# A change to a kernel

A Trainium2 kernel in raw Bass. Each change is traced through the code before it is run; then its result is given, and at the end why.

## The inputs

From the reference program:

~~~python
D_MODEL = 1024
BATCH = 1
SEQ = 1024
DEPTH = 1
DEC_BATCH = 8
DEC_SEQ = 4
PAST_LEN = 8192
PAGE_SIZE = 128
BRANCH_WIDTH = D_MODEL // 2
N_BRANCHES = 3
CONV_A_WIDTH = 31
CONV_A_GROUPS = 8
SGU_CHUNK = 128
SGU_HEADS = 8
CONV_C_WIDTH = 3
N_GROUPS = 4
EXPERTS_PER_GROUP = 8
N_EXPERTS = N_GROUPS * EXPERTS_PER_GROUP
TOP_K = 2
D_FF_EXPERT = D_MODEL // 2
MOE_BLOCK = 128
IN_COLS = 7 * BRANCH_WIDTH + N_BRANCHES * D_MODEL
EPS = 1e-6
kernel_name = "hybrid_conv_sgu_shortconv_hmoe_step"
_drawn_inputs = setup_inputs
def setup_inputs(seed: int = 0) -> dict:
    key = jax.random.key(seed)
    k = jax.random.split(key, 30)
    L, D, W, E, F = DEPTH, D_MODEL, BRANCH_WIDTH, N_EXPERTS, D_FF_EXPERT
    f32 = jnp.float32
    def nrm(i, shape, s):
        return jax.random.normal(k[i], shape, f32) * s
    return {
        "x_prompt": nrm(0, (BATCH, SEQ, D), 1.0),
        "x_sample": nrm(1, (DEC_BATCH, DEC_SEQ, D), 1.0),
        "c_prompt": nrm(2, (BATCH, D), 1.0),
        "c_sample": nrm(3, (DEC_BATCH, D), 1.0),
        "state_conv_a": nrm(4, (L, DEC_BATCH, CONV_A_WIDTH - 1, W), 0.5),
        "state_conv_c": nrm(5, (L, DEC_BATCH, CONV_C_WIDTH - 1, W), 1.0),
        "norm1_g": 1.0 + nrm(6, (L, D), 0.02),
        "norm2_g": 1.0 + nrm(7, (L, D), 0.02),
        "w_ada": nrm(8, (L, D, 6 * D), 0.3 * D ** -0.5),
        "b_ada": nrm(9, (L, 6 * D), 0.02),
        "w_in": nrm(10, (L, D, IN_COLS), D ** -0.5),
        "a_dw_w": nrm(11, (L, CONV_A_WIDTH, W), CONV_A_WIDTH ** -0.5),
        "a_dw_b": nrm(12, (L, W), 0.02),
        "a_norm_g": 1.0 + nrm(13, (L, W), 0.02),
        "a_norm_b": nrm(14, (L, W), 0.02),
        "b_norm_g": 1.0 + nrm(15, (L, W), 0.02),
        "b_norm_b": nrm(16, (L, W), 0.02),
        "b_spatial_w": nrm(17, (L, SGU_HEADS, SGU_CHUNK, SGU_CHUNK), SGU_CHUNK ** -0.5),
        "b_spatial_b": 1.0 + nrm(18, (L, SGU_HEADS, SGU_CHUNK), 0.02),
        "c_conv_w": nrm(19, (L, CONV_C_WIDTH, W), CONV_C_WIDTH ** -0.5),
        "w_branch": nrm(20, (L, N_BRANCHES, W, D), W ** -0.5),
        "w_out": nrm(21, (L, D, D), D ** -0.5),
        "w_router_g": nrm(22, (L, D, N_GROUPS), D ** -0.5),
        "b_router_g": nrm(23, (L, N_GROUPS), 0.01),
        "w_router_e": nrm(24, (L, D, E), D ** -0.5),
        "b_router_e": nrm(25, (L, E), 0.01),
        "w1": nrm(26, (L, E, D, F), D ** -0.5),
        "w3": nrm(27, (L, E, D, F), D ** -0.5),
        "w2": nrm(28, (L, E, F, D), F ** -0.5),
        "final_norm_g": 1.0 + nrm(29, (D,), 0.02),
    }
def setup_inputs(seed=0):
    import zlib
    import numpy as np
    out = dict(_drawn_inputs(seed))
    spreads = {}
    factors = {'norm2_g': 6.913,
     'a_dw_b': 8.0,
     'a_norm_g': 8.0,
     'a_norm_b': 8.0,
     'b_norm_g': 2.907,
     'b_norm_b': 2.8,
     'b_spatial_b': 8.0,
     'b_router_g': 8.0,
     'b_router_e': 8.0,
     'final_norm_g': 2.92}
    for name, (base, spread) in spreads.items():
        noise = np.random.default_rng([zlib.crc32(name.encode()), seed]).standard_normal(out[name].shape)
        drawn = base * np.exp(spread * noise) if base else spread * noise
        out[name] = __import__('jax').numpy.asarray(drawn.astype(out[name].dtype))
    for name, factor in factors.items():
        out[name] = (out[name] * factor).astype(out[name].dtype)
    return out
~~~

## The kernel

This version passes the check below. Parts that the changes do not touch are left out, as marked.

~~~python
import numpy as np
import concourse.bass as bass
from concourse import mybir
from contextlib import ExitStack
F32 = mybir.dt.float32
F32R = mybir.dt.float32r
BF16 = mybir.dt.bfloat16
I32 = mybir.dt.int32
U32 = mybir.dt.uint32
ALU = mybir.AluOpType
ACT = mybir.ActivationFunctionType
AX = mybir.AxisListType
P = 128
D = 1024
KD = D // P
W = D // 2
CW = W // P
SEQ, NS, TS = 1024, 8, 4
SMP = NS * TS
HALF = SEQ // 2
PT = HALF // P
TOK = SEQ + SMP
NT = 2 * PT + 1
KA, KC = 31, 3
HA, HC = KA - 1, KC - 1
# ... lines 26 to 29 left out
EPS = 1e-6
NB_A, NB_C, NB_B = 0, 2, 1
# ... lines 32 to 40 left out
GC0 = B0 + 2 * CW
GB0 = GC0 + 2 * KD
# ... lines 43 to 46 left out
AS, CS = HA + TS, HC + TS
NPAR = KA + KC + 3 + NS * HC
PAR_B, PAR_G, PAR_S, PAR_H = KA + KC, KA + KC + 1, KA + KC + 2, KA + KC + 3
# ... lines 50 to 53 left out
def build(nc, x_prompt, x_sample, c_prompt, c_sample, state_conv_a, state_conv_c, norm1_g, norm2_g,
# ... lines 55 to 59 left out
    with ctx:
        def sem(name):
            return ctx.enter_context(nc.semaphore(name))
# ... lines 63 to 74 left out
        def sb(name, shape, dt=F32):
            t, top[0] = at(name, shape, dt, top[0])
            return t
        TG = [HALF, HALF + SMP]
        TM = TG[1]
# ... lines 80 to 92 left out
        h_hi = sb("h_hi", [P, KD, TM], F32R)
        h_lo = sb("h_lo", [P, KD, TM], F32R)
# ... lines 95 to 99 left out
        act1_hi = sb("act1_hi", [P, CW, TM], F32R)
        act1_lo = sb("act1_lo", [P, CW, TM], F32R)
# ... lines 102 to 104 left out
        v_tok = sb("v_tok", [P, PT + 1, W])
# ... lines 106 to 110 left out
        a_in = sb("a_in", [P, CW, HA + HALF + NS * AS])
        conv = sb("conv", [P, CW, TM])
        xs = sb("xs", [P, 2, D])
        sig = sb("sig", [P, TM])
        chb = sb("chb", [P, TM])
        vT = sb("vT", [P, TM])
        g_at = top[0]
        gq = sb("gq", [P, TM])
        gt = sb("gt", [P, TM])
        htmp, _ = at("htmp", [P, KD, P], F32, g_at)
        ot = [sb(f"ot{s}", [P, TM]) for s in range(2)]
        p_in = sb("p_in", [P, HC + HALF + NS * CS])
        cv = sb("cv", [P, TM])
        a_tail = sb("a_tail", [P, CW, HA + SMP])
        p_tail = sb("p_tail", [P, CW, HC + SMP])
        p_hist = sb("p_hist", [P, CW, NS * HC])
        wsT = sb("wsT", [P, HEADS, P])
        wsS = sb("wsS", [SMP, HEADS, SMP])
        s_bias = sb("s_bias", [P, CW, P])
        bn_g = sb("bn_g", [P, W])
        bn_b = sb("bn_b", [P, W])
        parT = sb("parT", [P, CW, NPAR])
        n1T = sb("n1T", [P, KD])
        modT = sb("modT", [P, 3 * KD, 9])
        blk64 = sb("blk64", [P, P])
        blk2 = sb("blk2", [P, 2])
# ... lines 137 to 144 stand in the diff
        ny = sb("ny", [P, NT])
        nt_ = sb("nt_", [P, NT])
        r2y = sb("r2y", [P, NT])
        rw = sb("rw", [P, KD, NR])
        rb = sb("rb", [P, NR])
# ... lines 150 to 156 left out
        junk, _ = at("junk", [P, D], F32, act0_at)
# ... lines 158 to 167 left out
        hist, o = at("hist", [HA * TS, 2, W], F32, o)
# ... lines 169 to 190 left out
        yin, _ = at("yin", [P, 2, 2, D], F32, h_at)
# ... lines 192 to 241 left out
        z_free = [sem(f"z_free{s}") for s in range(2)]
        whi_ok, wlo_ok = sem("whi_ok"), sem("wlo_ok")
        item_mm = sem("item_mm")
        x_sq, x_n = sem("x_sq"), sem("x_n")
        hhi_ok, hlo_ok = sem("hhi_ok"), sem("hlo_ok")
        chi_ok, clo_ok = sem("chi_ok"), sem("clo_ok")
# ... lines 248 to 254 stand in the diff
        ot_ok = sem("ot_ok")
        xres_in = sem("xres_in")
        x1_sq = sem("x1_sq")
        ab_in = sem("ab_in")
        h2_ok, h2_out, x1_out = sem("h2_ok"), sem("h2_out"), sem("x1_out")
        st_out = sem("st_out")
        block = ctx.enter_context(nc.Block())
        H2 = TM // 2
        def zv(s, g):
            return z[s][:, 0, 0:HALF] if g == 0 else z[s][:, :, 0:H2]
        def tv(ap, g):
            return ap[:, 0:HALF] if g == 0 else ap[:, 0:TM].rearrange("p (b t) -> p b t", b=2)
        def chunk(t, i):
            return t[:, i, :] if isinstance(i, int) else \
                t[:, bass.ds(i, 1), :].rearrange("p o t -> p (o t)")
# ... lines 270 to 276 left out
        def seqs(ap):
            return ap.rearrange("p (n t) -> p n t", n=NS)
# ... lines 279 to 282 left out
        def slot_use(g, u):
            return NI // 2 * g + u
# ... lines 285 to 287 left out
        def use(s, *name):
            QFILL[name], QUSE[name] = (s, qn[s]), (s, qf[s])
            qn[s] += 1
            qf[s] += name[0] != "ada"
# ... lines 292 to 298 left out
        for t in range(PT):
            use(t % 2, "xT", 0, t)
        for g in range(2):
            if g:
                for i in range(PT):
                    use(0, "h2T", 0, i), use(1, "lg", 0, i)
            else:
                use_ada(range(4, 12))
            for i in range(CW):
                use(0, "vT", g, i)
            for t in range(PT + g):
# ... lines 310 to 321 stand in the diff
            use(0, "oT", g, 0), use(1, "oT", g, 1)
            if g == 0:
                use(0, "xT", 1, PT)
            for n in range(2, KD):
                use(n % 2, "oT", g, n)
        for i in range(PT + 1):
            use(0, "h2T", 1, i), use(1, "lg", 1, i)
        use(0, "rank"), use(1, "cnt"), use(1, "pos"), use(1, "list")
        def q_wait_free(pe, *name, more=0):
            s, n = QUSE[name]
            if n:
                pe.wait_ge(q_free[s], n + more)
            return s
        def q_wait_ready(eng, *name, more=0):
            s, n = QFILL[name]
            eng.wait_ge(q_ready[s], n + 1 + more)
            return s
        def q_wait_read(eng, *name, more=0):
            s, n = QUSE[name]
            eng.wait_ge(q_free[s], n + 1 + more)
# ... lines 342 to 345 left out
        def tiles(g):
            return [(t, P) for t in range(PT)] + ([(PT, SMP)] if g else [])
# ... lines 348 to 350 left out
        XT = [(g, t, rows) for g in range(2) for t, rows in tiles(g)]
        XN = {(g, t): n for n, (g, t, _) in enumerate(XT)}
        XUSE = {(g, t): sum(1 for gg, tt, _ in XT[:n] if tt % 2 == t % 2) for n, (g, t, _) in enumerate(XT)}
# ... lines 354 to 368 left out
        def dense_done(eng):
# ... lines 370 to 373 left out
            q_wait_read(eng, "lg", 1, PT)
# ... lines 375 to 660 left out
        def moe_vector(dve):
            def tt(out, a, b, op):
                return dve.tensor_tensor(out, a, b, op)
            def rsqrt(y, v, t):
                dve.drain()
                dve.tensor_scalar(y.bitcast(I32), v.bitcast(I32), 1, None, ALU.logical_shift_right)
                dve.drain()
                dve.tensor_scalar(y.bitcast(I32), y.bitcast(I32), -1, MAGIC, ALU.mult, ALU.add)
                for _ in range(3):
                    dve.drain()
                    tt(t, y, y, ALU.mult)
                    dve.drain()
                    dve.scalar_tensor_tensor(t, v, -0.5, t, ALU.mult, ALU.mult)
                    dve.drain()
                    last = dve.scalar_tensor_tensor(y, t, 1.5, y, ALU.add, ALU.mult)
                return last
# ... lines 677 to 827 left out
        def _(sp):
# ... lines 829 to 874 left out
        def _(pool):
            def x_load(g, t):
                s, rows = t % 2, dict(tiles(g))[t]
                if XUSE[g, t]:
                    gl, tl, _ = [k for k in XT if k[1] % 2 == s][XUSE[g, t] - 1]
                    q_wait_ready(pool, "xT", gl, tl)
                pool.dma_start(xs[0:rows, s, :], x_rows(g, t)).then_inc(x_in[s], 16)
# ... lines 882 to 898 left out
            pool.memset(a_in[:, :, 0:HA], 0.0).then_inc(consts, 1)
# ... lines 900 to 941 left out
            for j in range(12):
                pool.wait_ge(modr_ok, j + 1)
                pool.dma_start(mod_dram[:, j * 512:(j + 1) * 512], modr[:, j % 2, :]).then_inc(mod_out[j % 2], 16)
                if j == 3:
# ... lines 946 to 949 left out
                    for n in range(NS):
                        pool.dma_start(wsS[n * TS:(n + 1) * TS, :, n * TS:(n + 1) * TS],
                                       wsT[0:TS, :, 0:TS]).then_inc(bd_in, 16)
            def tail_out(g, t, rows):
                r0 = t * P + g * PT * P
                pool.dma_start(x1_dram[bass.ds(r0, rows), :], chunk(xres, t)[0:rows, :]).then_inc(x1_out, 16)
# ... lines 956 to 962 stand in the diff
                    pool.dma_start(new_a_sample[0, :, 0:HA - TS, :], state_conv_a[0, :, TS:HA, :]).then_inc(st_out, 16)
                    q_wait_read(pool, "stA")
                    q_wait_read(pool, "stC")
                    pool.dma_start(new_a_prompt[0, 0], xs[0:HA, 0, 0:W]).then_inc(st_out, 16)
                    pool.dma_start(new_c_prompt[0, 0], xs[0:HC, 1, 0:W]).then_inc(st_out, 16)
                    for n in range(NS):
                        pool.dma_start(new_a_sample[0, n, HA - TS:HA, :], xs[n * TS:(n + 1) * TS, 0, W:D]).then_inc(st_out, 16)
                        pool.dma_start(new_c_sample[0, n], xs[n * TS + TS - HC:(n + 1) * TS, 1, W:D]).then_inc(st_out, 16)
                    pool.wait_ge(v_out, 16)
                pool.wait_ge(blo_ok, CW * (g + 1))
                for t, rows in tiles(g):
# ... lines 974 to 982 left out
                q_wait_read(pool, "oT", g, KD - 1)
# ... lines 984 to 988 left out
            for off, buf in ((3, B2), (4, A2)):
                for n in range(NS):
                    pool.dma_start(buf[n * TS:(n + 1) * TS, :],
                                   mod_dram[1 + n:2 + n, off * D:(off + 1) * D].to_broadcast([TS, D])).then_inc(ab_in, 16)
# ... lines 993 to 995 left out
        def _(act):
            act.dma_start(crow[0:1, :], c_prompt).then_inc(c_in, 16)
            act.dma_start(crow[1:9, :], c_sample).then_inc(c_in, 16)
            def par(dst, src):
# ... lines 1000 to 1021 left out
            def x_square(g, t):
# ... lines 1023 to 1026 left out
                if n:
                    act.wait_ge(x_sq, n)
                act.activation(conv_flat[0:rows, 0:D], xs[0:rows, t % 2, :], ACT.Square,
                               accum_out=ssq[0:rows, n:n + 1]).then_inc(x_sq, 1)
            def h_round(g, t):
                rows = dict(tiles(g))[t]
                q_wait_read(act, "xT", g, t)
                if g and t == 0:
                    act.wait_ge(item_mm, item_no(0, O0 // 2, 0))
                act.activation(h_hi[:, :, t * P:t * P + rows], htmp[:, :, 0:rows], ACT.Copy).then_inc(hhi_ok, 1)
            def w_round(g, u, s, kn=KD):
                act.wait_ge(w_in_sem[s], slot_use(g, u) * 16 + 16)
# ... lines 1039 to 1043 left out
            s = q_wait_ready(act, "par")
            act.activation(parT[:], q[s][:, 0, 0:CW * 64].rearrange("p (c n) -> p c n", n=64)[:, :, 0:NPAR],
                           ACT.Copy).then_inc(q_free[s], 1)
            s = q_wait_ready(act, "n1")
            act.activation(n1T[:], q[s][:, 0, 0:KD], ACT.Copy).then_inc(q_free[s], 1)
            s = q_wait_ready(act, "hist")
# ... lines 1050 to 1054 left out
            s = q_wait_ready(act, "ws")
# ... lines 1056 to 1058 left out
            act.activation(p_hist[:], parT[:, :, PAR_H:NPAR], ACT.Copy).then_inc(aux_ok, 1)
# ... lines 1060 to 1065 left out
            def tail_squares(g):
                q_wait_read(act, "oT", g, KD - 1)
                if g:
                    q_wait_read(act, "lg", 0, PT - 1)
# ... lines 1070 to 1074 left out
            def tail_tile(g, t, rows=P):
                s = q_wait_ready(act, "h2T", g, 0, more=t)
                act.activation(h2T[:, :, 0:rows], q[s][:, :, :].rearrange("p b (k t) -> p (b k) t", t=P)[:, :, 0:rows],
                               ACT.Copy).then_inc(q_free[s], 1)
            for g in range(2):
                T = TG[g]
                def a_chunk(i):
                    act.wait_ge(item_mm, item_no(g, i, 0) + 1)
                    if g or first(i):
                        act.wait_ge(z_free[1], slot_use(g, i))
                    act.activation(tv(sig, g), zv(0, g), ACT.Sigmoid).then_inc(z_free[0], 1)
# ... lines 1086 to 1094 left out
                def c_chunk(i, u, s0):
                    for k in range(3):
                        uk, s = u + (s0 + k) // 2, (s0 + k) % 2
                        if k == 0:
                            act.wait_ge(item_mm, item_no(g, uk, s) + 1)
                            act.activation(tv(chb, g), zv(s, g), ACT.Copy).then_inc(z_free[s], 1)
                        w_round(g, uk + 1, s)
                        if k == 2:
                            act.wait_ge(z_free[s], slot_use(g, uk) + 1)
                            act.activation(chunk(act0_hi, i)[:, 0:T], cv[:, 0:T], ACT.Copy).then_inc(chi_ok, 1)
                if g == 0:
                    q_wait_ready(act, "ada", 11)
# ... lines 1107 to 1111 left out
                def b_item(i, s):
# ... lines 1113 to 1115 left out
                    act.wait_ge(z_free[1 - s], slot_use(g, u) + s)
# ... lines 1117 to 1119 left out
                def b_chunk(i, kn=KD):
                    b_item(i, 0)
                    w_round(g, i + (B0 // 2 + 1), 0)
                    b_item(i, 1)
                    w_round(g, i + (B0 // 2 + 1), 1, kn)
                    s = q_wait_ready(act, "vT", g, 0, more=i)
                    if g:
                        act.activation(v_tok[0:SMP, PT, bass.ds(i * P, P)], q[s][0:SMP, 1, 0:P], ACT.Copy)
                    act.activation(v_tok[:, 0:PT, bass.ds(i * P, P)],
                                   q[s][:, 0, :].rearrange("p (t c) -> p t c", c=P), ACT.Copy).then_inc(q_free[s], 1)
# ... lines 1130 to 1134 left out
                def gate(n0, i, k0=KD, k1=CW):
                    u = i + n0 // 2
                    act.wait_ge(item_mm, item_no(g, u, 0) + 1)
                    act.wait_ge(z_free[1], slot_use(g, u))
                    act.activation(tv(sig, g), zv(0, g), ACT.Sigmoid).then_inc(z_free[0], 1)
                    if k0:
                        w_round(g, u + 1, 0, k0)
                        w_round(g, u + 1, 1, k1)
                with act.Fori(0, KD) as i:
                    gate(GC0, i)
                if g == 0:
                    for s in range(2):
                        act.wait_ge(mod_out[s], 16 * 6)
                else:
                    act.wait_ge(h2_out, 16 * PT)
                    q_wait_read(act, "lg", 0, PT - 1)
                act.wait_ge(bb_ok, PT + g * (PT + 1))
                for c in range(CW):
                    act.activation(act1_hi[:, c, 0:T], u_sb[:, c, 0:T], ACT.Copy).then_inc(bhi_ok, 1)
                if g:
                    for k, rows in ((0, HA), (1, HC)):
                        s = q_wait_ready(act, ("stA", "stC")[k])
                        act.activation(xs[0:rows, k, 0:W], q[s][0:rows, 0, :], ACT.Copy)
                        act.activation(xs[0:SMP, k, W:D], q[s][0:SMP, 1, :], ACT.Copy).then_inc(q_free[s], 1)
                def squares(cs):
                    for c in cs:
                        q_wait_read(act, "mu", g, c)
                        act.activation(a_in[:, c, 0:T], conv[:, c, 0:T], ACT.Square).then_inc(asq_ok, 1)
                def silus(cs):
                    for c in cs:
                        n = CW * g + c
                        q_wait_read(act, "bc", g, c)
                        if n:
                            act.wait_ge(af_ok, n)
                        gain, shift = parT[:, c, PAR_G:PAR_G + 1], parT[:, c, PAR_S:PAR_S + 1]
                        act.activation(gq[:, 0:T], conv[:, c, 0:T], ACT.Sigmoid, bias=shift, scale=gain)
# ... lines 1171 to 1184 stand in the diff
                    act.wait_ge(alo_ok, CW)
                    x_square(1, 0)
                    x_square(1, 1)
                gate(GA0, KD - 1, None)
                def out_item(j, s, ready=None):
                    u = j + O0 // 2
                    act.wait_ge(item_mm, item_no(g, u, s) + 1)
                    if first(j) or g:
                        if isinstance(j, int):
                            q_wait_ready(act, "oT", g if j else 0, 2 * j - 2 + s if j else KD - 2 + s)
                        else:
                            q_wait_ready(act, "oT", g, 2 + s, more=j - 2)
# ... lines 1197 to 1201 left out
                    last.then_inc(ot_ok if g else z_free[s], 1)
# ... lines 1203 to 1228 left out
        def _(dve):
            def tt(out, a, b, op):
                return dve.tensor_tensor(out, a, b, op)
            def rsqrt(y, v, t):
                dve.drain()
                dve.tensor_scalar(y.bitcast(I32), v.bitcast(I32), 1, None, ALU.logical_shift_right)
                dve.drain()
                dve.tensor_scalar(y.bitcast(I32), y.bitcast(I32), -1, MAGIC, ALU.mult, ALU.add)
                for _ in range(3):
                    dve.drain()
                    tt(t, y, y, ALU.mult)
                    dve.drain()
                    dve.scalar_tensor_tensor(t, v, -0.5, t, ALU.mult, ALU.mult)
                    dve.drain()
                    last = dve.scalar_tensor_tensor(y, t, 1.5, y, ALU.add, ALU.mult)
                return last
            def w_low(g, u, s, kn=KD):
                dve.wait_ge(whi_ok, split_no(g, u, s) + 1)
                tt(w_lo[s][:, 0:kn, :], w_raw[s][:, 0:kn, :], w_hi[s][:, 0:kn, :].bitcast(F32),
                   ALU.subtract).then_inc(wlo_ok, 1)
            def x_norm(g, t):
                n, rows = XN[g, t], dict(tiles(g))[t]
                dve.wait_ge(x_sq, n + 1)
# ... lines 1252 to 1257 left out
            def x_mod(g, t):
                rows = dict(tiles(g))[t]
                dve.drain()
                s = q_wait_ready(dve, "xT", g, t)
# ... lines 1262 to 1315 left out
            def conv_taps(g, c, k, first_tap=False):
                src = chunk(a_in, c)
                wt = parT[:, c, k:k + 1] if isinstance(k, int) else parT[:, c, bass.ds(k, 1)]
                parts = [(conv[:, c, 0:HALF], src[:, bass.ds(k, HALF)])]
                if g:
                    parts.append((seqs(conv[:, c, HALF:TM]),
                                  src[:, HA + HALF:].rearrange("p (n t) -> p n t", t=AS)[:, :, bass.ds(k, TS)]))
                dve.drain()
                for out, x in parts:
                    if first_tap:
                        last = dve.tensor_scalar(out, x, wt, parT[:, c, PAR_B:PAR_B + 1], ALU.mult, ALU.add)
                    else:
                        last = dve.scalar_tensor_tensor(out, x, wt, out, ALU.mult, ALU.add)
                return last
# ... lines 1330 to 1338 left out
            def tail_logits(g, t, rows=P):
# ... lines 1340 to 1342 left out
                tt(dst, q[s][0:rows, 0, 0:NR], rb[0:rows, :], ALU.add).then_inc(q_free[s], 1)
            def tail_start(g):
                nt = PT + g
# ... lines 1346 to 1351 left out
            for g in range(2):
                T = TG[g]
                def a_chunk(i):
                    w_low(g, i + 1, 0)
                    s = 1
                    dve.wait_ge(z_free[0], slot_use(g, i) + 1)
# ... lines 1358 to 1363 left out
                    last.then_inc(z_free[1], 1)
# ... lines 1365 to 1370 left out
                if g == 0:
                    dve.wait_ge(consts, N_CONST)
                    q_wait_read(dve, "hist")
# ... lines 1374 to 1389 left out
                def c_chunk(i, u, s0, taps):
# ... lines 1391 to 1398 left out
                    dve.wait_ge(z_free[sh], slot_use(g, uh) + 1)
# ... lines 1400 to 1404 left out
                    last.then_inc(z_free[sc], 1)
# ... lines 1406 to 1411 left out
                    for k in range(KC):
                        dve.drain()
                        wt = parT[:, i, KA + k:KA + k + 1] if isinstance(i, int) else \
                            parT[:, bass.ds(i, 1), KA + k:KA + k + 1].rearrange("p a b -> p (a b)")
                        parts = [(cv[:, 0:HALF], p_in[:, k:k + HALF])]
# ... lines 1417 to 1424 left out
                    for k in taps[len(taps) // 2:]:
                        conv_taps(g, 0, k)
                    dve.drain()
                    dve.wait_ge(item_mm, item_no(g, ub, sb_) + 1)
                    tt(tv(cv, g), zv(sb_, g), tv(cv, g), ALU.mult).then_inc(z_free[sb_], 1)
                    w_low(g, ub + 1, sb_)
                    n = i + CW * g
                    dve.wait_ge(chi_ok, n + 1)
                    tt(chunk(act0_lo, i)[:, 0:T], cv[:, 0:T], chunk(act0_hi, i)[:, 0:T].bitcast(F32),
                       ALU.subtract).then_inc(clo_ok, 1)
                conv_taps(g, 0, 0, True)
# ... lines 1436 to 1442 stand in the diff
                    dve.wait_ge(gq_ok, n + 1)
                    dve.tensor_scalar(gt[:, 0:T], gq[:, 0:T], GELU1, GELU0, ALU.mult, ALU.add)
                    dve.drain()
                    tt(tv(gt, g), tv(gt, g), zv(s, g), ALU.mult).then_inc(gt_ok, 1)
                    dst = vT
                    if s == 0:
                        if first(i):
                            q_wait_ready(dve, "vT", g, 0, more=i - 1)
                        out = tv(vT, g)
                    else:
                        out = tv(chunk(u_sb, i), g)
                    dve.wait_ge(gs_ok, n + 1)
                    tt(out, tv(gq, g), zv(s, g), ALU.mult).then_inc(z_free[s], 1)
# ... lines 1456 to 1474 stand in the diff
                        w_low(g, u + 1, 0, k0)
                    dve.wait_ge(z_free[0], slot_use(g, u) + 1)
                    dve.wait_ge(item_mm, item_no(g, u, 1) + 1)
                    m = chunk(macc, i)
                    if b == NB_C:
                        tt(tv(m, g), zv(1, g), tv(sig, g), ALU.mult).then_inc(z_free[1], 1)
                    else:
                        tt(tv(chb, g), zv(1, g), tv(sig, g), ALU.mult).then_inc(z_free[1], 1)
                        dve.drain()
                        last = tt(m[:, 0:T], m[:, 0:T], chb[:, 0:T], ALU.add)
                        if b == NB_A:
# ... lines 1486 to 1505 stand in the diff
                    src = q[s][:, 0, 0:CW * rows].rearrange("p (c t) -> p c t", t=rows)
                    ut = u_sb[:, :, t * P:t * P + rows]
                    dve.drain()
                    if rows == P:
                        tt(tmp, src, s_bias[:], ALU.add).then_inc(q_free[s], 1)
                    else:
                        for c in range(CW):
                            last = tt(seqs(tmp[:, c, :]), seqs(src[:, c, :]),
                                      s_bias[:, c:c + 1, 0:TS].to_broadcast([P, NS, TS]), ALU.add)
# ... lines 1515 to 1535 stand in the diff
                if g:
                    spatial(PT, SMP)
                for c in range(CW):
                    dve.wait_ge(bhi_ok, CW * g + c + 1)
                    tt(act1_lo[:, c, 0:T], u_sb[:, c, 0:T], act1_hi[:, c, 0:T].bitcast(F32), ALU.subtract).then_inc(blo_ok, 1)
                def parts_of(c, s):
                    p = [(conv[:, c, 0:HALF], q[s][:, 0, :])]
                    return p + [(conv[:, c, HALF:TM], q[s][:, 1, 0:SMP])] if g else p
                def centre(cs):
                    for c in cs:
                        s = q_wait_ready(dve, "mu", g, c)
                        for x, m in parts_of(c, s):
                            last = tt(x, x, m, ALU.subtract)
# ... lines 1549 to 1555 stand in the diff
                        last = dve.tensor_scalar(rs_v[0:rows, cc, t, :], src[0:rows, cc, t, :], EPS, None, ALU.add)
                    last.then_inc(q_free[s], 1)
                    a, b, c = (x[:, cc, :, :].rearrange("p c t j -> p (c t j)") for x in (rs_y, rs_v, rs_t))
                    rsqrt(a, b, c).then_inc(rs_ok, 1)
                def normed(c):
                    s = q_wait_ready(dve, "bc", g, c)
# ... lines 1562 to 1564 left out
                def silus(cs):
                    normed(cs[0])
                    for c in cs:
                        n = CW * g + c
                        if c + 1 in cs:
                            normed(c + 1)
                        dve.wait_ge(ay_ok, n + 1)
# ... lines 1572 to 1594 stand in the diff
                    x_norm(1, 0)
                    x_norm(1, 1)
                gated(NB_A, GA0, KD - 1, None)
                def out_smp(j, s):
                    if not g:
# ... lines 1600 to 1603 left out
                    tt(seqs(ot[s][:, HALF:TM]), seqs(zsample(s)), g1.unsqueeze(2).to_broadcast([P, NS, TS]),
                       ALU.mult).then_inc(z_free[s], 1)
                def out_add(j, s):
                    if isinstance(j, int):
                        q_wait_ready(dve, "oT", g, 2 * j + s)
                    else:
                        q_wait_ready(dve, "oT", g, 2 + s, more=j - 1)
# ... lines 1611 to 1615 left out
                    tt(x, q[s][:, 0, :].rearrange("p (t c) -> p t c", c=P), x, ALU.add).then_inc(q_free[s], 1)
# ... lines 1617 to 1656 left out
        def _(pe):
# ... lines 1658 to 1666 left out
            s = q_wait_free(pe, "hist")
# ... lines 1668 to 1672 left out
            s = q_wait_free(pe, "ws")
# ... lines 1674 to 1676 left out
            s = q_wait_free(pe, "sic")
# ... lines 1678 to 1681 left out
            q_wait_read(pe, "sic")
# ... lines 1683 to 1706 left out
            def item(g, u, s, hi, lo, kn=KD):
                pe.wait_ge(wlo_ok, split_no(g, u, s) + 1)
                if g or first(u):
                    pe.wait_ge(z_free[s], slot_use(g, u))
                for b, t0, t1 in halves(g):
                    for k in range(kn):
                        out = z[s][:, b, 0:t1 - t0]
                        pe.matmul(out, w_hi[s][:, k, :], hi[:, k, t0:t1], start=(k == 0), stop=False)
                        pe.matmul(out, w_hi[s][:, k, :], lo[:, k, t0:t1], start=False, stop=False)
                        last = pe.matmul(out, w_lo[s][:, k, :], hi[:, k, t0:t1], start=False, stop=(k == kn - 1))
                last.then_inc(item_mm, 1)
# ... lines 1718 to 1724 left out
            def logits(g, t, rows=P):
                q_wait_read(pe, "h2T", g, 0, more=t)
# ... lines 1727 to 1731 left out
            for g in range(2):
                T = TG[g]
                pe.wait_ge(hlo_ok, PT + g * (PT + 1))
# ... lines 1735 to 1747 left out
                if g == 0:
                    for j in range(4, 12):
                        if j == 4:
                            q_wait_free(pe, "ada", 4)
# ... lines 1752 to 1756 left out
                def v_chunk(i):
# ... lines 1758 to 1761 left out
                    pe.wait_ge(z_free[0], slot_use(g, i + B0 // 2) + 1)
# ... lines 1763 to 1767 left out
                def pairs(n0, lo, hi_, xh, xl):
                    if hi_ == lo + 1:
                        item(g, lo + n0 // 2, 0, h_hi, h_lo)
                        item(g, lo + n0 // 2, 1, xh, xl, CW)
                        return
                    with pe.Fori(lo, hi_) as i:
                        item(g, i + n0 // 2, 0, h_hi, h_lo)
                        item(g, i + n0 // 2, 1, xh, xl, CW)
                pe.wait_ge(clo_ok, CW * (g + 1))
                pairs(GC0, 0, PT, act0_hi, act0_lo)
                def spatial(t, rows=P):
                    s = q_wait_free(pe, "sp", g, t)
                    pe.wait_ge(vn_ok, PT + g * (PT + 1))
                    if t == PT:
                        pe.wait_ge(bd_in, 16 * NS)
                    for h in range(HEADS):
                        ws = wsT[:, h, :] if t < PT else wsS[:, h, :]
                        last = pe.matmul(q[s][64 * (h % 2):64 * (h % 2) + 64, 0, (h // 2) * rows:(h // 2 + 1) * rows],
                                         v_tok[0:rows, t, 64 * h:64 * h + 64], ws, start=True, stop=True)
                    last.then_inc(q_ready[s], 1)
                spatial(0)
                for i in range(PT, KD):
                    if i - PT + 1 < PT:
                        spatial(i - PT + 1)
                    elif g:
                        spatial(PT, SMP)
                    pairs(GC0, i, i + 1, act0_hi, act0_lo)
                if g:
                    for name, src, n in (("stA", a_tail, HA), ("stC", p_tail, HC)):
                        s = q_wait_free(pe, name)
                        for c in range(CW):
# ... lines 1799 to 1842 stand in the diff
                pairs(GA0, 1, KD, act0_hi, act0_lo)
                def out_item(j, s):
                    u = j + O0 // 2
                    pe.wait_ge(w_in_sem[s], slot_use(g, u) * 16 + 16)
                    pe.wait_ge(z_free[s], slot_use(g, u))
# ... lines 1848 to 1852 left out
                def out_transpose(j, s):
                    if isinstance(j, int):
                        q_wait_free(pe, "oT", g, 2 * j + s)
                    else:
                        pe.wait_ge(q_free[s], QUSE["oT", g, 2 + s][1] + (j - 1))
                    pe.wait_ge(z_free[s], slot_use(g, j + O0 // 2) + 1)
# ... lines 1859 to 1892 left out
def kernel(**inputs):
# ... lines 1894 to 1897 left out
    for name in _INS:
        a = np.ascontiguousarray(inputs[name])
        arrays[f"in_{name}_dram"] = a
        args.append(nc.dram_tensor(f"in_{name}_dram", a.shape, mybir.dt.from_np(a.dtype), kind="ExternalInput").ap())
    for i, shape in enumerate(_OUTS):
        args.append(nc.dram_tensor(f"out_{i}_dram", shape, F32, kind="ExternalOutput").ap())
# ... lines 1904 to 1906 left out
~~~

## The check

Each version is built for the chip and then run in the instruction-level simulator with its race detector on. The run must end, and the outputs must be finite and agree with the reference within bounds. A version can fail by a data race, a semaphore race, a deadlock, NaN or inf, wrong values, a read of memory that it has not written, or a refusal by the build. The simulator fills memory that was never written with NaN and refuses most reads of bytes that still belong to an earlier tile. The race detector takes semaphore waits and drains, with what follows from them, as order. Queue order serves between TensorE's matmuls and transposes, except in the row-tile case below; on another engine it does not order a compute instruction's write after an earlier compute instruction's read, whatever the distance. It also counts as data races, when nothing orders them, two engines on one PSUM bank and 32-partition quadrant, reads included; two matmuls from different row tiles of one tiling mode into one bank and quadrant; and two Pool instructions in which different Q7 cores both read or both write the same 16 partitions, the cores being counted from each operand's start partition. A wait on an engine's compute instruction covers its earlier compute instructions. Most reads of SBUF or PSUM bytes last written under another tensor's name are refused, padding included.

## Change 1, to the kernel above

~~~diff
--- before.py
+++ after.py
@@ -137,8 +137,8 @@
         rs_v = sb("rs_v", [P, CW, PT + 1, 2])
         rs_y = sb("rs_y", [P, CW, PT + 1, 2])
         rs_t = sb("rs_t", [P, CW, PT + 1, 2])
-        bn6 = sb("bn6", [P, 6])
-        mv = sb("mv", [P, 2])
+        bn6 = sb("bn6", [P, PT + 1, 6])
+        mv = sb("mv", [P, PT + 1, 2])
         ssq = sb("ssq", [P, NT])
         ssq2 = sb("ssq2", [P, NT])
         nv = sb("nv", [P, NT])
@@ -248,7 +248,7 @@
         gt_ok, gs_ok, gq_ok = sem("gt_ok"), sem("gs_ok"), sem("gq_ok")
         vT_ok, vn_ok, v_out = sem("vT_ok"), sem("vn_ok"), sem("v_out")
         bb_ok, bhi_ok, blo_ok = sem("bb_ok"), sem("bhi_ok"), sem("blo_ok")
-        cnv_ok = sem("cnv_ok")
+        cnv_ok, cnvp_ok = sem("cnv_ok"), sem("cnvp_ok")
         asq_ok, rs_ok, ay_ok, af_ok, ahi_ok, alo_ok = (
             sem(n) for n in ("asq_ok", "rs_ok", "ay_ok", "af_ok", "ahi_ok", "alo_ok"))
         macc_ok = sem("macc_ok")
@@ -310,12 +310,11 @@
                 use(t % 2, "sp", g, t)
             if g:
                 use(0, "stA"), use(1, "stC")
-            for c in range(3):
+            for c in range(CW):
                 use(c % 2, "mu", g, c)
-            use(1, "var", g, 0)
-            for c in range(3):
+            use(1, "var", g)
+            for c in range(CW):
                 use(c % 2, "bc", g, c)
-            use(0, "mu", g, 3), use(1, "var", g, 3), use(0, "bc", g, 3)
             if g == 0:
                 for t in range(PT):
                     use(t % 2, "xT", 1, t)
@@ -956,7 +955,30 @@
                 n_ = before_wait(pool, PT * g + t + 1)
                 pool.wait_ge(h2_ok, n_)
                 pool.dma_start(h2_dram[bass.ds(r0, rows), :], h2s[0:rows, :]).then_inc(h2_out, 16)
+            def conv_taps(g):
+                q_wait_read(pool, "par")
+                q_wait_read(pool, "hist")
+                pool.wait_ge(z_free[1], slot_use(g, CW - 1) + 1)
+                pool.wait_ge(x_sq, (PT, 2 * PT + 1)[g])
+                if g:
+                    pool.wait_ge(alo_ok, CW)
+                for k in range(KA):
+                    for c in (2, 3):
+                        wt = parT[:, c, k:k + 1]
+                        parts = [(conv[:, c, 0:HALF], a_in[:, c, k:k + HALF])]
+                        if g:
+                            parts.append((seqs(conv[:, c, HALF:TM]),
+                                          a_in[:, c, HA + HALF:].rearrange("p (n t) -> p n t", t=AS)[:, :, k:k + TS]))
+                        for out, x in parts:
+                            if k == 0:
+                                last = pool.tensor_scalar(out, x, wt, parT[:, c, PAR_B:PAR_B + 1], ALU.mult, ALU.add)
+                            else:
+                                last = pool.scalar_tensor_tensor(out, x, wt, out, ALU.mult, ALU.add)
+                    if k == KA - 1:
+                        last.then_inc(cnvp_ok, 1)
+                    pool.drain()
             for g in range(2):
+                conv_taps(g)
                 if g == 1:
                     pool.wait_ge(vn_ok, 2 * PT + 1)
                     pool.dma_start(new_v_sample[0].rearrange("n t c -> (n t) c"), v_tok[0:SMP, PT, :]).then_inc(v_out, 16)
@@ -1171,14 +1193,13 @@
                         act.activation(gt[:, 0:T], conv[:, c, 0:T], ACT.Identity, bias=shift, scale=gain).then_inc(ay_ok, 1)
                         act.wait_ge(af_ok, n + 1)
                         act.activation(act0_hi[:, c, 0:T], conv[:, c, 0:T], ACT.Copy).then_inc(ahi_ok, 1)
-                squares(range(3))
+                squares(range(CW))
                 gate(GB0, 0)
-                silus(range(3))
-                with act.Fori(1, KD - 1) as i:
+                silus([0, 1])
+                gate(GB0, 1)
+                silus([2, 3])
+                with act.Fori(2, KD) as i:
                     gate(GB0, i)
-                squares([3])
-                gate(GB0, KD - 1)
-                silus([3])
                 with act.Fori(0, KD - 1) as i:
                     gate(GA0, i)
                 if g == 0:
@@ -1436,7 +1457,6 @@
                 with dve.Fori(0, CW // 2) as i:
                     c_chunk(i * 2, i * 3 + C0 // 2, 0, [i * 15 + (1 + k) for k in range(8)])
                     c_chunk(i * 2 + 1, i * 3 + (C0 // 2 + 1), 1, [i * 15 + (9 + k) for k in range(7)])
-                cnv = [CW * g]
                 def b_item(i, s):
                     n = i * 2 + (2 * CW * g + s)
                     u = i + B0 // 2
@@ -1456,19 +1476,19 @@
                 def b_chunk(i, taps, kn=KD):
                     b_item(i, 0)
                     w_low(g, i + (B0 // 2 + 1), 0)
-                    for k in taps[:4]:
+                    for k in taps[:1]:
                         conv_taps(g, 1, k)
                     b_item(i, 1)
                     w_low(g, i + (B0 // 2 + 1), 1, kn)
-                    for k in taps[4:]:
+                    for k in taps[1:]:
                         conv_taps(g, 1, k)
                 if g:
                     dve.wait_ge(x1_out, 16 * PT)
                 conv_taps(g, 1, 0, True)
-                b_chunk(0, range(1, 9))
+                b_chunk(0, range(1, 3))
                 with dve.Fori(1, CW - 1) as i:
-                    b_chunk(i, [i * 8 + (k + 1) for k in range(8)])
-                b_chunk(CW - 1, range(25, 31), CW)
+                    b_chunk(i, [i * 2 + (k + 1) for k in range(2)])
+                b_chunk(CW - 1, range(7, 9), CW)
                 def gated(b, n0, i, k0=KD, k1=CW):
                     u = i + n0 // 2
                     if k0:
@@ -1486,20 +1506,27 @@
                             last.then_inc(macc_ok, 1)
                     if k0:
                         w_low(g, u + 1, 1, k1)
-                def v_norm(t, rows=P):
-                    v = chunk(v_tok, t)[0:rows, :]
-                    dve.bn_stats(bn6[0:rows, :], v)
+                def v_stats():
+                    nt = PT + g
+                    for t, rows in tiles(g):
+                        dve.bn_stats(bn6[0:rows, t, :], v_tok[0:rows, t, :])
                     dve.drain()
-                    dve.bn_aggr(mv[0:rows, :], bn6[0:rows, :])
+                    for t, rows in tiles(g):
+                        dve.bn_aggr(mv[0:rows, t, :], bn6[0:rows, t, :])
                     dve.drain()
-                    dve.tensor_scalar(nv[0:rows, 0:1], mv[0:rows, 1:2], EPS, None, ALU.add)
-                    rsqrt(ny[0:rows, 0:1], nv[0:rows, 0:1], nt_[0:rows, 0:1])
+                    dve.tensor_scalar(nv[:, 0:nt], mv[:, 0:nt, 1:2].rearrange("p t o -> p (t o)"), EPS, None, ALU.add)
+                    rsqrt(ny[:, 0:nt], nv[:, 0:nt], nt_[:, 0:nt])
+                def v_norm(ts):
+                    vs = [(t, r, v_tok[0:r, t, :]) for t, r in tiles(g) if t in ts]
                     dve.drain()
-                    dve.tensor_scalar(v, v, mv[0:rows, 0:1], ny[0:rows, 0:1], ALU.subtract, ALU.mult)
+                    for t, r, v in vs:
+                        dve.tensor_scalar(v, v, mv[0:r, t, 0:1], ny[0:r, t:t + 1], ALU.subtract, ALU.mult)
                     dve.drain()
-                    tt(v, v, bn_g[0:rows, :], ALU.mult)
+                    for t, r, v in vs:
+                        tt(v, v, bn_g[0:r, :], ALU.mult)
                     dve.drain()
-                    tt(v, v, bn_b[0:rows, :], ALU.add).then_inc(vn_ok, 1)
+                    for t, r, v in vs:
+                        tt(v, v, bn_b[0:r, :], ALU.add).then_inc(vn_ok, 1)
                 def spatial(t, rows=P):
                     s = q_wait_ready(dve, "sp", g, t)
                     tmp = gt[:, 0:CW * rows].rearrange("p (c t) -> p c t", t=rows)
@@ -1515,21 +1542,21 @@
                         last.then_inc(q_free[s], 1)
                     dve.drain()
                     tt(ut, tmp, ut, ALU.mult).then_inc(bb_ok, 1)
-                conv_taps(g, 2, 0, True)
                 q_wait_read(dve, "vT", g, CW - 1)
-                if g:
-                    v_norm(PT, SMP)
-                with dve.Fori(0, PT) as i:
+                k = 9
+                for i in range(KD):
                     gated(NB_C, GC0, i)
-                    v_norm(i)
-                    for k in range(3):
-                        conv_taps(g, 2, i * 3 + (1 + k))
-                k = 1 + 3 * PT
-                for i in range(PT, KD):
-                    gated(NB_C, GC0, i)
-                    spatial(i - PT)
-                    for _ in range(4 if i < KD - 2 else 5):
-                        last = conv_taps(g, 2, k)
+                    if i == 0:
+                        v_stats()
+                    elif i < 3:
+                        v_norm((2 * i - 2, 2 * i - 1))
+                    elif i == 3:
+                        if g:
+                            v_norm((PT,))
+                    else:
+                        spatial(i - PT)
+                    for _ in range((2, 2, 2, 4, 3, 3, 3, 3)[i]):
+                        last = conv_taps(g, 1, k)
                         k += 1
                 assert k == KA
                 last.then_inc(cnv_ok, 1)
@@ -1549,7 +1576,7 @@
                         last.then_inc(q_free[s], 1)
                 def inverse(cs):
                     c0, n = cs[0], len(cs)
-                    s = q_wait_ready(dve, "var", g, c0)
+                    s = q_wait_ready(dve, "var", g)
                     src = q[s][:, 0, 0:CW * (PT + 1) * 2].rearrange("p (c t j) -> p c t j", c=CW, j=2)
                     cc = slice(c0, c0 + n)
                     for t, rows in tiles(g):
@@ -1572,23 +1599,14 @@
                         tt(conv[:, c, 0:T], gq[:, 0:T], gt[:, 0:T], ALU.mult).then_inc(af_ok, 1)
                         dve.wait_ge(ahi_ok, n + 1)
                         tt(act0_lo[:, c, 0:T], conv[:, c, 0:T], act0_hi[:, c, 0:T].bitcast(F32), ALU.subtract).then_inc(alo_ok, 1)
-                centre(range(3))
-                conv_taps(g, 3, 0, True)
+                centre(range(CW))
                 gated(NB_B, GB0, 0)
-                inverse(range(3))
-                silus(range(3))
-                with dve.Fori(1, KD - 2) as i:
+                inverse(range(CW))
+                silus([0, 1])
+                gated(NB_B, GB0, 1)
+                silus([2, 3])
+                with dve.Fori(2, KD) as i:
                     gated(NB_B, GB0, i)
-                    for k in range(5):
-                        conv_taps(g, 3, i * 5 + (k - 4))
-                gated(NB_B, GB0, KD - 2)
-                for k in range(26, 31):
-                    last = conv_taps(g, 3, k)
-                last.then_inc(cnv_ok, 1)
-                centre([3])
-                gated(NB_B, GB0, KD - 1)
-                inverse([3])
-                silus([3])
                 with dve.Fori(0, KD - 1) as i:
                     gated(NB_A, GA0, i)
                 if g == 0:
@@ -1799,44 +1817,42 @@
                             transposed(q[s][0:n, 0, c * P:(c + 1) * P], src[:, c, 0:n])
                             last = transposed(q[s][0:SMP, 1, c * P:(c + 1) * P], src[:, c, n:n + SMP])
                         last.then_inc(q_ready[s], 1)
-                def mean(c, n_cnv):
+                def mean(c):
                     s = q_wait_free(pe, "mu", g, c)
-                    pe.wait_ge(cnv_ok, n_cnv)
+                    pe.wait_ge(cnv_ok if c < 2 else cnvp_ok, g + 1)
                     last = pe.matmul(q[s][:, 0, :], blk64[:], conv[:, c, 0:HALF], start=True, stop=True)
                     if g:
                         last = pe.matmul(q[s][:, 1, 0:SMP], blk64[:], conv[:, c, HALF:TM], start=True, stop=True)
                     last.then_inc(q_ready[s], 1)
                 def variance(cs):
-                    s = q_wait_free(pe, "var", g, cs[0])
+                    s = q_wait_free(pe, "var", g)
                     for c in cs:
                         pe.wait_ge(asq_ok, CW * g + c + 1)
                         for t, rows in tiles(g):
                             o = (c * (PT + 1) + t) * 2
                             last = pe.matmul(q[s][0:rows, 0, o:o + 2], a_in[:, c, t * P:t * P + rows], blk2[:], start=True, stop=True)
                     last.then_inc(q_ready[s], 1)
-                def spread(c, n_rs):
+                def spread(c):
                     s = q_wait_free(pe, "bc", g, c)
-                    pe.wait_ge(rs_ok, n_rs)
+                    pe.wait_ge(rs_ok, g + 1)
                     for t, rows in tiles(g):
                         for j in range(2):
                             last = pe.matmul(q[s][64 * j:64 * j + 64, t // PT, (t % PT) * P:(t % PT) * P + rows],
                                              rs_y[0:rows, c, t, j:j + 1].to_broadcast([rows, 64]),
                                              ident[0:rows, 0:rows], start=True, stop=True)
                     last.then_inc(q_ready[s], 1)
-                for c in range(3):
-                    mean(c, 2 * g + 1)
+                for c in range(CW):
+                    mean(c)
+                item(g, GB0 // 2, 0, h_hi, h_lo)
+                variance(range(CW))
                 pe.wait_ge(blo_ok, CW * (g + 1))
-                item(g, GB0 // 2, 0, h_hi, h_lo)
-                variance(range(3))
                 item(g, GB0 // 2, 1, act1_hi, act1_lo, CW)
-                for c in range(3):
-                    spread(c, 2 * g + 1)
-                pairs(GB0, 1, KD - 1, act1_hi, act1_lo)
-                mean(3, 2 * g + 2)
-                item(g, GB0 // 2 + KD - 1, 0, h_hi, h_lo)
-                variance([3])
-                item(g, GB0 // 2 + KD - 1, 1, act1_hi, act1_lo, CW)
-                spread(3, 2 * g + 2)
+                spread(0)
+                spread(1)
+                pairs(GB0, 1, 2, act1_hi, act1_lo)
+                spread(2)
+                spread(3)
+                pairs(GB0, 2, KD, act1_hi, act1_lo)
                 item(g, GA0 // 2, 0, h_hi, h_lo)
                 pe.wait_ge(alo_ok, CW * (g + 1))
                 item(g, GA0 // 2, 1, act0_hi, act0_lo, CW)
~~~

### Trace

1. Hunks in order.
 - `bn6`, `mv` grow to `[P, PT + 1, 6]` and `[P, PT + 1, 2]`, 128 bytes more per partition.
 - New semaphore `cnvp_ok`.
 - Slot schedule: `mu` 0..3, one `var`, `bc` 0..3.
 - Pool: new `conv_taps(g)` on `conv`/`a_in` chunks 2 and 3.
 - ACT: `squares(range(CW))`, silus split as [0,1] and [2,3] around `gate(GB0, 1)`.
 - DVE: `cnv` removed, chunk-1 taps spread over B and GC; `v_norm` split into `v_stats` and `v_norm(ts)`; chunk 2 and 3 taps gone; centre and inverse done once.
 - PE: `mean`, `variance`, `spread` thresholds and order.

2. Tap counts. DVE chunk 1: tap 0; `b_chunk(0, range(1, 3))` gives 1, 2; i=1 gives 3, 4; i=2 gives 5, 6; the last gives 7, 8. Then `k = 9` and (2,2,2,4,3,3,3,3) sums to 22, so k ends at 31 and `assert k == KA` holds. Pool runs k = 0..30 on both of its chunks. No tap is lost or repeated.

3. Pool inputs. Does Pool read `a_in` before it is filled? It waits `z_free[1]` for `slot_use(g, CW - 1) + 1`, the increment of A item 3 made by DVE's `last.then_inc(z_free[1], 1)`; it also waits for the reads of "par" and "hist", as DVE does for "hist". The body of `a_chunk` is left out, so which instruction carries the halo copy is not visible; nothing printed contradicts the wait. The g = 0 halo comes from Pool's own `pool.memset(a_in[:, :, 0:HA], 0.0)`, which increments `consts`; where DVE's A chunks stand relative to its `consts` wait is in left-out lines.

4. Pool accumulation. Tap k+1 reads what tap k wrote in `conv`. `pool.drain()` ends each k, and the writes inside one k (chunks 2 and 3, prompt and sample) are disjoint. All operands start at partition 0, so each Q7 core stays on its own partitions; none is in PSUM. The Trainium skill describes elementwise work on GpSimd, but does not say whether `scalar_tensor_tensor` is accepted there.

5. Writes over earlier users. ACT's `conv_flat[0:rows, 0:D]` covers 1024 words, hence chunk 0 (544) and 480 words of chunk 1; Pool's chunks are not touched, and x_sq 4 or 9 is awaited anyway. At g = 1, `alo_ok >= 4` follows DVE's last g = 0 read of `conv`; ACT's copy precedes it through `ahi_ok`. ACT's squares overwrite `a_in` chunks 2 and 3 only after "mu" was read, which follows `mean`, which waits `cnvp_ok >= g + 1`. The increment sits on Pool's last tap and covers its earlier taps. This closes.

6. Can Pool block a producer? At g = 0 the body next waits on `blo_ok`. At g = 1 it formerly waited for `vn_ok` 9, so nothing needed earlier stands behind the taps. For x_sq = 9 the load of x(1, PT) must already be issued: its "xT" use precedes oT 2, and Pool's `q_wait_read(pool, "oT", g, KD - 1)` of g = 0 could not be met without it. No cycle.

7. PE, ACT and DVE order. Slots: mu 0,1,0,1; var 1; bc 0,1,0,1, and PE issues them in that order. `mean(2)` needs `centre` of chunk 0, which DVE reaches after `blo_ok`. ACT squares all four chunks, then gates B item 0. PE issues mean 3, item 0, variance, item 1; DVE gates item 0, inverts (rs_ok = g + 1), and does silus [0,1]. PE issues spread 0 and 1, pair 1, spread 2 and 3; DVE gates 1, then does silus [2,3]. Moving the `blo_ok` wait below item 0 is safe, because that item reads only `h_hi`/`h_lo`, and the wait still precedes the item using `act1_hi`. No deadlock.

8. `vn_ok`. `v_norm((0, 1))` and `((2, 3))` add 4; at g = 1 the PT tile adds 1, making 9. PE's `spatial(0)` waits 4 or 9, after items 0..3, which DVE finishes by i = 3. This closes.

9. `v_stats` rows. For t < 4 rows are 128. At g = 1, `tiles(1)` ends with (4, 32). The printed writers are `dve.bn_stats(bn6[0:rows, t, :], ...)` and `dve.bn_aggr(mv[0:rows, t, :], bn6[0:rows, t, :])`, and of column 4 they write only `mv[0:32, 4, :]`.

10. Its reader is `dve.tensor_scalar(nv[:, 0:nt], mv[:, 0:nt, 1:2].rearrange("p t o -> p (t o)"), EPS, ...)` with nt = PT + g = 5. It reads all 128 partitions of column 4, so `mv[32:128, 4, 1]` is included. Who writes that? The diff adds no memset, and column 4 did not exist before: `mv` was `[P, 2]`, in the printed lines written and read by the same `rows`. No unseen old line can name the new column unless it clears the whole tensor, for which the printed row-limited use shows no need. At g = 0 nt = 4 and all rows are full, so the doubt concerns only the second half.

11. Does it matter that the result is discarded? `v_norm` uses only `ny[0:r, t:t + 1]`, so the finite outputs would be unaffected. But the read itself happens: if no left-out line writes the other 96 partitions, they hold the NaN fill when DVE takes them, and the check refuses reads of memory that was not written. By contrast, `rs_v` is also read over full rows in `inverse`, even its unwritten t = 4 column at g = 0; that pattern predates the change, so its filling must lie in left-out setup lines.

12. Remaining hazards in the new block: `v_stats` has drains between stats, aggregate and add, and `rsqrt` begins with one; `v_norm` drains before each dependent stage, with separate tiles inside a stage. These close.

13. Weighing. The Pool taps and reordered waits hold as far as printed lines show; acceptance of the Pool op and the hidden halo writer are smaller doubts. The read of `mv[32:128, 4, 1]` at g = 1 occurs on every schedule, with no printed writer. The forecast is a refused read of never-written memory, which might instead be reported as NaN on the way.

Verdict before the run: it reads memory that it has not written, or goes out of bounds (chance of passing: 10 in 100).

### Result

The version was refused by the build.

~~~text
ValueError: I-964: Engine Pool is invalid for TensorScalarPtr instruction. Must be DVE. A scalar_tensor_tensor runs only on the Vector engine (DVE), and the compiler refuses the program. Use nc.vector.scalar_tensor_tensor
  line 1920, in kernel: build(nc, *args)
  line 873, in build: @block.gpsimd
  line 981, in _: conv_taps(g)
  line 976, in conv_taps: last = pool.scalar_tensor_tensor(out, x, wt, out, ALU.mult, ALU.add)
~~~

## Trying a fix

The message puts the refusal at `last = pool.scalar_tensor_tensor(out, x, wt, out, ALU.mult, ALU.add)`: that instruction exists only on DVE. The change moved the taps of chunks 2 and 3 to Pool, and every k from 1 to 30 uses it. The k = 0 branch, `pool.tensor_scalar`, had been passed already. This repair keeps those taps on Pool, as a product into scratch, a drain, and a sum into `conv`. `ot` supplies two [P, TM] tiles: the g = 0 transposes of them end before Pool's wait for oT KD - 1, and their next writers follow items which PE issues after waiting for `cnvp_ok`. A new tile might not fit, so `ot` is taken. Step 10's suspected separate fault, 96 rows of `mv` column PT that no printed line writes at g = 1, is guarded against as well by a memset before `bn_aggr`.

~~~diff
--- before.py
+++ after.py
@@ -964,4 +964,5 @@
                     pool.wait_ge(alo_ok, CW)
                 for k in range(KA):
+                    sums = []
                     for c in (2, 3):
                         wt = parT[:, c, k:k + 1]
@@ -970,9 +971,15 @@
                             parts.append((seqs(conv[:, c, HALF:TM]),
                                           a_in[:, c, HA + HALF:].rearrange("p (n t) -> p n t", t=AS)[:, :, k:k + TS]))
-                        for out, x in parts:
+                        for n, (out, x) in enumerate(parts):
                             if k == 0:
                                 last = pool.tensor_scalar(out, x, wt, parT[:, c, PAR_B:PAR_B + 1], ALU.mult, ALU.add)
                             else:
-                                last = pool.scalar_tensor_tensor(out, x, wt, out, ALU.mult, ALU.add)
+                                tmp = seqs(ot[c - 2][:, HALF:TM]) if n else ot[c - 2][:, 0:HALF]
+                                pool.tensor_scalar(tmp, x, wt, None, ALU.mult)
+                                sums.append((out, tmp))
+                    if sums:
+                        pool.drain()
+                        for out, tmp in sums:
+                            last = pool.tensor_tensor(out, tmp, out, ALU.add)
                     if k == KA - 1:
                         last.then_inc(cnvp_ok, 1)
@@ -1509,4 +1516,6 @@
                 def v_stats():
                     nt = PT + g
+                    if g:
+                        dve.memset(mv[:, PT, :], 0.0)
                     for t, rows in tiles(g):
                         dve.bn_stats(bn6[0:rows, t, :], v_tok[0:rows, t, :])
~~~

Pool now uses only `tensor_scalar` and `tensor_tensor`, with drains on both sides of each sum, so products and partial sums are ordered and the arithmetic is unchanged. The `mv` memset precedes the drain before `bn_aggr`. No space is added. The risks are a left-out alias or user of `ot`, and left-out writers of `a_in` that Pool's waits do not cover, which the refusal would have hidden. A pass is somewhat more likely than not. Chance of passing: 62 in 100.

The patched version passed the check.

The run confirms that the check accepts the chunk 2 and 3 taps on Pool as product and sum (the patched version was not run on a chip). The patch cures the fault for the check and gives up the fused form. The choice of `ot` rests partly on left-out lines for its users. The `mv` memset was not tested alone, so "separate fault" is unproven.

## Why change 1 failed

The deciding rule comes from the build's own message: the fused multiply-add form is accepted only on the Vector engine. Before the change every printed call of it was issued by `dve`, which protected these lines. Order, start partitions and waits do not enter, because the instruction is refused while the program is being built.

On a chip. The build refuses this version, so no program exists and nothing reaches a chip.

The trace in hindsight. Step 4 met the deciding line. What it says of order and partitions holds, but it left the acceptance of `scalar_tensor_tensor` on Pool open, and step 13 wrongly ranked that as a smaller doubt. The printed change showed the risk: every `scalar_tensor_tensor` printed in the earlier kernel is issued by `dve`, and this was its first printed use on `pool`. That points at a question to settle first, though it is not a proof, since `tensor_tensor` is also printed only on `dve` there and Pool accepted it in the patched version.

Steps 10, 11 and 13 rested the forecast on the full-row read `mv[:, 0:nt, 1:2]`. The build stopped before any read could happen, so the result does not bear that forecast out. The patched version fills the column first, so its pass does not show that the read would have been refused. Step 10 inferred the absence of a writer from a lack of need, although it found no printed writer, and step 11 granted that the unused rows cannot reach an output.

The tap count of 31, the `vn_ok` totals 4 and 9 and the 128 added bytes recount correctly.

To carry over. When work moves from the Vector engine to Pool, check first that each instruction form is accepted on Pool, before tracing order and data: here `tensor_scalar` and `tensor_tensor` were accepted, and `scalar_tensor_tensor` was refused.
